# A change to a kernel

A Trainium2 kernel in raw Bass for eight cores. Each change is traced through the code before it is run; then its result is given, and at the end why.

## The inputs

From the reference program:

~~~python
D_MODEL = 1024
BATCH = 2
SEQ = 8192
DEPTH = 4
N_A = DEPTH // 2
N_B = DEPTH - N_A
POOL_WINDOWS = (2, 4, 8, 16)
POOL_GROUPS = len(POOL_WINDOWS)
GC = D_MODEL // POOL_GROUPS
HEAD_DIM = 64
N_HEADS = D_MODEL // HEAD_DIM
N_KV = max(1, N_HEADS // 8)
GROUP = N_HEADS // N_KV
WINDOW = 128
BLK = WINDOW
D_FF = 2816
CONV_W = 3
EPS = 1e-5
kernel_name = "yoco_pool_swa_sink_convffn"
def setup_inputs(seed: int = 0) -> dict:
    key = jax.random.key(seed)
    ks = jax.random.split(key, 20)
    f32 = jnp.float32
    nrm = lambda k, shp, s: jax.random.normal(k, shp, f32) * s
    KVW = 2 * N_KV * HEAD_DIM
    QW = N_HEADS * HEAD_DIM
    return {
        "x": nrm(ks[0], (BATCH, SEQ, D_MODEL), 1.0),
        "norm1_g": 1.0 + nrm(ks[1], (DEPTH, D_MODEL), 0.02),
        "norm2_g": 1.0 + nrm(ks[2], (DEPTH, D_MODEL), 0.02),
        "pool_w": nrm(ks[3], (N_A, POOL_GROUPS, GC, GC), GC ** -0.5),
        "pool_scale": 1.0 + nrm(ks[4], (N_A, D_MODEL), 0.02),
        "kv_norm_g": 1.0 + nrm(ks[5], (D_MODEL,), 0.02),
        "w_kv": nrm(ks[6], (D_MODEL, KVW), D_MODEL ** -0.5),
        "b_kv": nrm(ks[7], (KVW,), 0.02),
        "w_q": nrm(ks[8], (N_B, D_MODEL, QW), D_MODEL ** -0.5),
        "b_q": nrm(ks[9], (N_B, QW), 0.02),
        "sinks": nrm(ks[10], (N_B, N_HEADS), 1.0),
        "w_o": nrm(ks[11], (N_B, QW, D_MODEL), QW ** -0.5),
        "b_o": nrm(ks[12], (N_B, D_MODEL), 0.02),
        "ffn_up": nrm(ks[13], (DEPTH, D_MODEL, 2 * D_FF), D_MODEL ** -0.5),
        "ffn_conv_w": nrm(ks[14], (DEPTH, CONV_W, 2 * D_FF), CONV_W ** -0.5),
        "ffn_conv_b": nrm(ks[15], (DEPTH, 2 * D_FF), 0.02),
        "ffn_down": nrm(ks[16], (DEPTH, D_FF, D_MODEL), D_FF ** -0.5),
        "final_g": 1.0 + nrm(ks[17], (D_MODEL,), 0.02),
    }
~~~

## The kernel

This version passes the check below. Parts that the changes do not touch are left out, as marked.

~~~python
import numpy as np
from contextlib import ExitStack
import concourse.bass as bass
import concourse.mybir as mybir
from concourse.bass_utils import run_bass_kernel_spmd
F32 = mybir.dt.float32
BF16 = mybir.dt.bfloat16
AF = mybir.ActivationFunctionType
ALU = mybir.AluOpType
NCORES = 8
D = 1024
NCH = 8
SEQ = 8192
TOWN = 2048
# ... lines 15 to 17 left out
NFC = 22
DEPTH = 4
N_A = 2
EPS = 1e-5
KOFF = 132
POOL_ORDER = (0, 2, 3, 1)
# ... lines 24 to 29 stand in the diff
    [(-2, 684), (684, 1366), (1366, 2048)],
    [(0, 684), (684, 1366), (1366, 2048)],
# ... lines 32 to 34 left out
WMAX = 736
# ... lines 36 to 38 left out
def tile_of(l, m):
    o0, e = FFN_TILES[l][m]
    ms = o0 - 2 if m == 0 else o0
    mid = (ms - (16 if m == 0 and l < N_A else 0) + e) // 4 * 2
    return o0, e, ms, mid
def vec_layout():
# ... lines 45 to 51 stand in the diff
def rep_layout():
    lay = {}
    off = 0
# ... lines 55 to 63 left out
def host_prep(inputs):
    x = np.asarray(inputs["x"], dtype=np.float32)
    vl, nv = vec_layout()
# ... lines 67 to 82 left out
    col = np.arange(128)[None, :]
# ... lines 84 to 96 left out
        t0 = (core % 4) * TOWN
        first = (core % 4) == 0
# ... lines 99 to 132 left out
        self.pre = pre
        self.f0 = f0
        self.rel = rel
# ... lines 136 to 141 left out
    def next(self, fills=1):
        p = self.k % self.n
        self.k += 1
        u = Use(p, self.rels[p], self.fills[p], self.rels[p] + 1)
        self.fills[p] += fills
        self.rels[p] += 1
        return u
# ... lines 149 to 151 left out
    def up(self):
        self.n += 1
        return self.n
# ... lines 155 to 161 left out
    q0, e, ms, mid = att_shape(l, m)
# ... lines 163 to 175 left out
    us = units_of(l, m)
    q0, e, ms, mid = att_shape(l, m)
# ... lines 178 to 215 left out
def plan_of(t):
    out = []
    for k, n in enumerate(GROUPS[t]):
        out += [-1] * n + [k]
    return out[:-1]
def early_steps(t, j):
    return 1 if t > 0 or 4 <= j < 17 else 0 if j < 4 else 2
def build_program():
    nc = bass.Bass("TRN2", target_bir_lowering=False)
    vl, nv = vec_layout()
    rl, nr = rep_layout()
    dr = {}
    def din(name, shape):
        dr[name] = nc.dram_tensor(name, shape, F32, kind="ExternalInput").ap()
# ... lines 230 to 240 left out
    with ExitStack() as st:
# ... lines 242 to 248 left out
        wr = [sb(f"wr{i}", [128, SLOT], BF16) for i in range(NSLOT)]
        sw = [sb(f"sw{i}", [128, 4096], BF16) for i in range(2)]
        hn1w = 16 + WMAX
        SQN = 4 * (AW // 2)
        UB = NCH * AW + 2 * SQN
        U = sb("U", [128, UB], BF16)
        FT = sb("ft", [128, 5 * FW], F32)
# ... lines 256 to 266 left out
        vecs = sb("vecs_sb", [128, nv], F32)
        reps = sb("reps_sb", [128, nr], F32)
# ... lines 269 to 271 left out
        hz = U[:, 0:NCH * (16 + hn1w)].rearrange("p (c t) -> p c t", c=NCH)
        hn1 = hz[:, :, 16:16 + hn1w]
        PO = NCH * (16 + hn1w)
# ... lines 275 to 283 left out
        def ft_sq(i):
            return FTh[:, i * 2 * FW:(i + 1) * 2 * FW]
        edge = [FT[:, i * 256:(i + 1) * 256].rearrange("p (c t) -> p c t", c=8) for i in range(2)]
        emean = U[:, PO + 4 * hn1w:PO + 4 * hn1w + 256].bitcast(F32).rearrange("p (c t) -> p c t", c=8)
        psix = FT[:, 3104:3104 + FW]
# ... lines 289 to 295 stand in the diff
        ptr = FTh[:, 2176:3200]
        ppr = [FTh[:, 3200 + i * 1024:4224 + i * 1024] for i in range(2)]
# ... lines 298 to 308 left out
        def pair(u, lo, hi, p0=0, p1=128):
            return PS[p0:p1, u.p * 1024 + lo:u.p * 1024 + hi]
        def bank(u, lo, hi):
            return PS[:, 3072 + u.p * 512 + lo:3072 + u.p * 512 + hi]
        def sem(name):
            return st.enter_context(nc.semaphore(name))
        full = [sem(f"pair_full{i}") for i in range(3)]
        free = [sem(f"pair_free{i}") for i in range(3)]
        dfull = [sem(f"bank_full{i}") for i in range(2)]
        dfree = [sem(f"bank_free{i}") for i in range(2)]
        wfull = [sem(f"w_loaded{i}") for i in range(NSLOT)]
        sfull = [sem(f"sw_loaded{i}") for i in range(2)]
# ... lines 321 to 326 stand in the diff
        csetup = sem("constants_set")
        ev = sem("up_copied")
        sil = sem("silu_made")
        sq = sem("squares_made")
# ... lines 331 to 333 left out
        n1s = sem("norm1_made")
        hns = sem("norm2_made")
# ... lines 336 to 338 left out
        psm = sem("pool_sum")
        pds = sem("pool_difference")
# ... lines 341 to 353 left out
        mul = sem("gated")
# ... lines 355 to 399 left out
        def _(e):
            P, B = Ring(3), Ring(2)
            wi, si, rt = Tick(), Tick(), Tick()
            def stats_part(dst, u, sem_full, v, n, i):
                for c in range(4):
                    o = e.matmul(dst, lhsT=ones[:], rhs=v[:, c * n:(c + 1) * n], start=i == 0 and c == 0, stop=i == 1 and c == 3)
                o.then_inc(sem_full[u.p], 1)
# ... lines 407 to 412 left out
            def front():
# ... lines 414 to 426 left out
                def half(g, dd, u, hf, own):
                    a, n, col = ((0, nA, 512 - nA), (nA, nB, 512))[hf]
# ... lines 429 to 435 left out
                def cut(g, dd, u):
                    col = 512 - nA + z0 - 16
# ... lines 438 to 440 left out
                def means(g, dd, v):
                    u = P.next()
                    us.append(u)
                    e.wait_ge(free[u.p], u.pre)
                    for a, n, col in ((0, nA, 512 - nA), (nA, nB, 512)):
# ... lines 446 to 452 stand in the diff
                half(2, 0, us[0], 0, False)
                e.wait_ge(sq, nsq.up())
                stats_part(bank(uB, 0, nB), uB, dfull, pool_sq(1), nB, 1)
# ... lines 456 to 460 left out
                e.wait_ge(pds, 1)
                for (g, dd), u in zip(jobs, us):
                    cut(g, dd, u)
                e.wait_ge(n1s, 13)
                for (g, dd), u in zip(jobs, us):
# ... lines 466 to 471 stand in the diff
                us.append(u)
                e.wait_ge(free[u.p], u.pre)
                half(1, 1, u, 0, False)
                half(1, 1, u, 0, True)
# ... lines 476 to 490 stand in the diff
                uA, uB = n1use[t] = B.next(), B.next()
                nsq.n += 4
                for _ in range(5):
                    yield
                e.wait_ge(dfree[uA.p], uA.pre)
# ... lines 496 to 498 left out
                e.wait_ge(dfree[uB.p], uB.pre)
# ... lines 500 to 502 left out
            def half_stats(u, sqb, i, n):
                e.wait_ge(sq, nsq.up())
                stats_part(pair(u, 0, n), u, full, sqb, n, i)
# ... lines 506 to 680 left out
            def final(i):
# ... lines 682 to 688 left out
                e.wait_ge(free[uB.p], uB.pre)
# ... lines 690 to 694 left out
            def up(t, side):
                l, m = TILES[t]
                o0, en, ms, mid = tile_of(l, m)
# ... lines 698 to 708 stand in the diff
                            for k in range(8):
                                if j == 0 and gv == 0 and k < 7:
                                    e.wait_ge(hns, 14 * t + 7 * hf + k + 1)
                                if j == 0 and gv == 0 and k == 7:
                                    e.wait_ge(free[n2use[t][hf].p], n2use[t][hf].rel)
                                z = e.matmul(pair(u, col, col + n), lhsT=uw[:, k, gv, :], rhs=h[:, k, a:a + n], start=k == 0, stop=k == 7)
                        z.then_inc(full[u.p], 1)
# ... lines 716 to 724 left out
            def first_groups(t, dws, spans, o0):
                us = [B.next(), B.next()]
                cuts = (0, 17, 19, 20, 21, NFC)
                for f0, f1 in zip(cuts, cuts[1:]):
                    e.wait_ge(mul, NFC * t + f1)
                    for u, dw, (a, b) in zip(us, dws, spans):
                        if f0 == 0:
                            e.wait_ge(dfree[u.p], u.pre)
                        for f in range(f0, f1):
                            z = e.matmul(bank(u, 0, b - a), lhsT=dw[:, f, :], rhs=G[:, f, a - o0:b - o0], start=f == 0, stop=f == NFC - 1)
                        if f1 == NFC:
                            z.then_inc(dfull[u.p], 1)
            def down(t, side):
# ... lines 738 to 740 left out
                for step in plan_of(t):
# ... lines 742 to 744 left out
                    dc, hf = divmod(g, 2)
                    if hf == 0:
                        w = wi.up() - 1
                        dw = wr[w % NSLOT][:, 0:2816].rearrange("p (f c) -> p f c", f=NFC)
                        e.wait_ge(wfull[w % NSLOT], 16 * (w // NSLOT + 1))
# ... lines 750 to 756 left out
            def down_last(t, side):
                l, m = TILES[t]
                o0, en, ms, mid = tile_of(l, m)
# ... lines 760 to 783 stand in the diff
                u = P.next(2)
                e.wait_ge(free[u.p], u.pre)
                half_stats(u, ft_sq(0), 0, n)
                half_stats(u, ft_sq(1), 1, n)
# ... lines 788 to 809 left out
        def _(e):
# ... lines 811 to 815 left out
            def root(ps):
                e.activation(out=ps, in_=ps, func=AF.Ln, bias=epsc[:, 0:1]).then_inc(lnr, 1)
                e.wait_ge(lnr, nln.up())
                e.activation(out=ps, in_=ps, func=AF.Exp, scale=-0.5).then_inc(rr, 1)
            def front():
                base, a, mid, en = early_geo(0)
# ... lines 822 to 827 left out
                e.wait_ge(dfull[uA.p], uA.f0 + 2)
                root(bank(uA, 512 - nA, 512))
                e.wait_ge(xin[2], 16)
# ... lines 831 to 837 stand in the diff
                e.wait_ge(dfull[uB.p], uB.f0 + 2)
                root(bank(uB, 0, nB))
                a, nA = a + 16, nA - 16
                us = [P.next() for _ in range(8)]
# ... lines 842 to 855 stand in the diff
                nA, nB = mid - a, en - mid
                uA, uB = B.next(), B.next()
# ... lines 858 to 919 left out
            def attn(t):
# ... lines 921 to 923 left out
                W = en - ms
# ... lines 925 to 1006 left out
            def final(i):
# ... lines 1008 to 1017 left out
                e.wait_ge(full[uA.p], uA.f0 + 2)
                root(pair(uA, 0, nA))
                yield
                e.wait_ge(full[uB.p], uB.f0 + 2)
# ... lines 1022 to 1024 left out
            def up(t, side):
                l, m = TILES[t]
                o0, en, ms, mid = tile_of(l, m)
                W = en - o0
# ... lines 1029 to 1034 stand in the diff
                        i = (NFC * t + j) * 2 + gv
                        fc = gv * NFC + j
                        u = P.next()
                        us.append(u)
                        if i >= 5:
                            e.wait_ge(mul, (i - 5) // 2 + 1)
                        e.wait_ge(full[u.p], u.f0 + 1)
                        e.activation(out=F_of(i)[:, 0:W], in_=pair(u, off + 2, off + 2 + W), func=AF.Identity, bias=vcol("cb", l * 44 + fc),
                                     scale=vcol("cw", cwb + 88 + fc)).then_inc(ev, 1)
                    A = F_of((NFC * t + j) * 2)[:, 0:W]
                    e.wait_ge(free[us[0].p], us[0].rel)
# ... lines 1046 to 1048 left out
            def piece(t0, n, d):
                u = P.next(2)
                e.wait_ge(dfree[d.p], d.rel)
                squares(ft_sq(0), 0, t0, n)
                squares(ft_sq(1), 4, t0, n)
                e.wait_ge(full[u.p], u.f0 + 2)
                root(pair(u, 0, n))
# ... lines 1056 to 1096 left out
        def _(e):
            P, B = Ring(3), Ring(2)
            nrr, n1, hn, cr, ps_, nrc, nmg, ns = Tick(), Tick(), Tick(), Tick(), Tick(), Tick(), Tick(), Tick()
# ... lines 1100 to 1102 left out
            def early(t, joint):
                l, m = TILES[t]
                base, a, mid, en = early_geo(t)
                dst = hn1 if l < N_A else hna
                nA, nB = mid - a, en - mid
                T = en - base
# ... lines 1109 to 1111 left out
                if l < N_A and m > 0:
                    e.tensor_copy(hn1[:, :, 0:16], carry1[:]).then_inc(car, 1)
# ... lines 1114 to 1120 stand in the diff
                    for c in ALLC:
                        if l == N_A:
                            z = e.tensor_tensor(dst[:, c, t0 - base:t0 - base + n], x_sb[:, c, t0 + HX:t0 + HX + n], r, ALU.mult)
                        else:
                            z = apply(dst[:, c, t0 - base:t0 - base + n], t0, n, "n1g", l * 8, c, r)
                        if c < 7:
# ... lines 1127 to 1137 stand in the diff
                e.wait_ge(dfree[uB.p], uB.rel)
                if l < N_A and m < 2:
                    e.tensor_copy(carry1[:], hn1[:, :, T - 16:T]).then_inc(car, 1)
                    cr.up()
                if l < N_A and m == 0:
                    o0, _, ms, _ = tile_of(l, m)
                    e.tensor_copy(h16[:], hn1[:, :, 16 - ms:32 - ms]).then_inc(car, 1)
                    cr.up()
                yield
            def half_norm(t, hf, u, ps, done, cs=ALLC):
                l, m = TILES[t]
                base, a, mid, en = norm2_geo(t)
                t0, t1 = ((a, mid), (mid, en))[hf]
                n = t1 - t0
                if cs[0] == 0:
                    if hf == 0 and m > 0:
                        e.tensor_copy(h[:, :, 0:2], carry2[:]).then_inc(car, 1)
                        e.wait_ge(car, cr.up())
                    e.wait_ge(rr, nrr.up())
                for c in cs:
                    z = apply(h[:, c, t0 - base:t0 - base + n], t0, n, "n2g", l * 8, c, ps)
                    z.then_inc(hns if c < 7 else done[u.p], 1)
                    if c < 7:
                        hn.up()
                if hf == 1 and m < 2 and cs[-1] == 7:
                    e.wait_ge(hns, hn.n)
# ... lines 1164 to 1170 stand in the diff
                e.wait_ge(psm, ps_.up())
# ... lines 1172 to 1184 stand in the diff
                base, a, mid, en = early_geo(0)
                nA, nB = mid - a, en - mid
                T = en - base
                z0 = -base
                uA, uB = B.next(2), B.next(2)
                def norm(u, t0, n, r):
                    e.wait_ge(rr, nrr.up())
                    for c in ALLC:
                        z = apply(hn1[:, c, t0 - base:t0 - base + n], t0, n, "n1g", 0, c, r)
                        if c < 7:
                            n1.up()
                        z.then_inc(n1s if c < 7 else dfree[u.p], 1)
# ... lines 1197 to 1204 stand in the diff
                norm(uA, a, nA, bank(uA, 512 - nA, 512))
                e.wait_ge(n1s, n1.n)
# ... lines 1207 to 1231 stand in the diff
                e.scalar_tensor_tensor(fw2[:, :, z0:z0 + 16], hn1[:, 0:2, z0:z0 + 16], -2.0, emean[:, 0:2, :], ALU.mult, ALU.add).then_inc(pds, 1)
# ... lines 1233 to 1239 stand in the diff
                for u, dc in zip(us, (4, 5, 2, 6, 7, 3, 0, 1)):
                    e.wait_ge(full[u.p], u.f0 + 1)
                    xa = x_sb[:, dc, a + 16 + HX:en + HX]
# ... lines 1243 to 1251 stand in the diff
                W = en - ms
                T = 16 + W
                z0 = 16 - ms
                nA, nB = mid - ms, en - mid
                us = []
                ns.up()
                def away(z, w0, w1):
                    return [(w0, w1)] if m > 0 else [(w0, z), (z + 16, w1)]
                def first_sums():
# ... lines 1261 to 1266 stand in the diff
                def sums(c):
                    src = hn1[:, c, :]
# ... lines 1269 to 1274 stand in the diff
                        z = e.scalar_tensor_tensor(src[:, z0:z0 + 16], emean[:, c, :], 1.0 / win, h16[:, c, :], ALU.mult, ALU.subtract)
                    z.then_inc(pds, 1)
                    e.wait_ge(pds, nd.up())
                def update(dc, u):
                    e.wait_ge(full[u.p], u.f0 + 1)
                    xa = x_sb[:, dc, ms + HX:en + HX]
# ... lines 1281 to 1298 stand in the diff
                yield
                half_norm(t, 0, uA, pair(uA, 0, nA), free)
# ... lines 1301 to 1326 left out
                    e.scalar_tensor_tensor(xa, pair(u, 0, b - a), vcol("bo", j * 8 + dc), xa, ALU.add, ALU.add).then_inc(free[u.p], 1)
# ... lines 1328 to 1394 left out
                        e.tensor_scalar(ap, ap, vcol("flag", 0), None, ALU.mult).then_inc(zro, 1)
# ... lines 1396 to 1434 left out
            def up(t, side):
                l, m = TILES[t]
                o0, en, ms, mid = tile_of(l, m)
                W = en - o0
                nA = mid - o0 + 2
                off = 512 - nA
                cwb = l * 132
                for j in range(NFC):
                    for gv in range(2):
                        i = (NFC * t + j) * 2 + gv
                        fc = gv * NFC + j
                        u = P.next()
                        A = F_of(i)[:, 0:W]
                        e.wait_ge(ev, i + 1)
                        e.scalar_tensor_tensor(A, pair(u, off + 1, off + 1 + W), vcol("cw", cwb + 44 + fc), A, ALU.mult, ALU.add).then_inc(cv1, 1)
                        e.wait_ge(cv1, i + 1)
                        e.scalar_tensor_tensor(A, pair(u, off, off + W), vcol("cw", cwb + fc), A, ALU.mult, ALU.add).then_inc(free[u.p], 1)
                    for _ in range(early_steps(t, j)):
                        next(side, None)
# ... lines 1454 to 1467 left out
            def piece(t0, n):
                u = P.next(2)
                scale_out(t0, n, u)
                scaled(u)
# ... lines 1472 to 1481 left out
            bk = vecs[:, vl["bk"]:vl["bk"] + 1]
            e.tensor_scalar(bk, bk, 0.125, None, ALU.mult).then_inc(car, 1)
            cr.up()
            e.memset(hz[:, :, 0:16], 0.0).then_inc(car, 1)
            cr.up()
            front()
            for t in range(NT):
# ... lines 1489 to 1491 left out
                for _ in ear:
                    pass
# ... lines 1494 to 1509 stand in the diff
                        e.tensor_scalar(ap, ap, vcol("flag", 0), None, ALU.mult).then_inc(zro, 1)
# ... lines 1511 to 1522 stand in the diff
        def _(e):
            P, B = Ring(3), Ring(2)
# ... lines 1525 to 1548 left out
            def load_s(u=None):
                i = si.n
                if i >= len(splan):
                    return
                si.up()
                ap, n = splan[i]
                if u is not None:
                    e.wait_ge(full[u.p], u.f0 + 1)
                e.dma_start(out=sw[i % 2][:, 0:n], in_=ap).then_inc(sfull[i % 2], 16)
# ... lines 1558 to 1605 left out
                def sums(c):
                    src = hn1[:, c, :]
                    s = psix[:, 16:T]
                    e.tensor_tensor(s, src[:, 16:T], src[:, 15:T - 1], ALU.add).then_inc(pst, 1)
                    for k in (2, 3):
                        e.wait_ge(pst, npt.up())
                        e.tensor_tensor(s, s, src[:, 16 - k:T - k], ALU.add).then_inc(pst, 1)
                    e.wait_ge(pst, npt.up())
                    e.tensor_scalar(s, s, 0.25, None, ALU.mult).then_inc(pst, 1)
                    e.wait_ge(pst, npt.up())
                    for a, b in [(16, T)] if m > 0 else [(16, z0), (z0 + 16, T)]:
                        z = e.tensor_tensor(src[:, a:b], psix[:, a:b], src[:, a:b], ALU.subtract)
                    if m == 0:
                        z = e.tensor_tensor(src[:, z0:z0 + 16], emean[:, c, :], h16[:, c, :], ALU.subtract)
                    z.then_inc(pdp, 1)
                    e.wait_ge(pdp, npd.up())
# ... lines 1622 to 1715 left out
            def sides(t):
                for kind, a, b in side_stages(t):
                    if kind == "kv":
                        yield from kv(a)
                    elif kind == "final":
                        yield from final(a)
                    elif kind == "pool":
                        yield from pool(t + 1)
# ... lines 1724 to 1731 stand in the diff
            B.next(2)
            B.next(2)
# ... lines 1734 to 1741 stand in the diff
                o0, en, ms, mid = tile_of(l, m)
                W = en - o0
                ear = early(t + 1) if t + 1 < NT else iter(())
                for j in range(NFC):
# ... lines 1746 to 1748 left out
                    e.wait_ge(sil, NFC * t + j + 1)
                    e.wait_ge(free[u.p], u.rel)
                    e.tensor_tensor(G[:, j, 0:W], F_of(i)[:, 0:W], F_of(i + 1)[:, 0:W], ALU.mult).then_inc(mul, 1)
# ... lines 1752 to 1785 left out
        def _(e):
            xv = dr["xT"].rearrange("(c p) t -> p c t", p=128)
            yv = yT.rearrange("(c p) t -> p c t", p=128)
            x0 = tile_of(0, 0)[3]
# ... lines 1790 to 1800 stand in the diff
            n = 0
            o0, en, ms, mid = tile_of(3, 2)
# ... lines 1803 to 1822 left out
        t0 = (core % 4) * TOWN
        out[b, t0:t0 + TOWN, :] = np.asarray(res.results[core]["yT"]).T
    return out
~~~

## The check

Each version is built for the chip and then run in the instruction-level simulator with its race detector on. The run must end, and the outputs must be finite and agree with the reference within bounds. A version can fail by a data race, a semaphore race, a deadlock, NaN or inf, wrong values, a read of memory that it has not written, or a refusal by the build. The simulator fills memory that was never written with NaN and refuses most reads of bytes that still belong to an earlier tile.

## Change 1, to the kernel above

~~~diff
--- before.py
+++ after.py
@@ -24,6 +24,7 @@
 ALLC = list(range(NCH))
 NSLOT = 4
 SLOT = 2816
+LAST_ORDER = (4, 5, 0, 1, 2, 3, 6, 7)
 FFN_TILES = [
     [(-150, 584), (584, 1316), (1316, 2048)],
     [(-132, 584), (584, 1316), (1316, 2048)],
@@ -45,7 +46,7 @@
     lay = {}
     off = 0
     for name, n in [("n1g", 32), ("n2g", 32), ("psc", 16), ("kvg", 8), ("fing", 8), ("bq", 16),
-                    ("bo", 16), ("cw", 4 * 3 * 44), ("cb", 4 * 44), ("bk", 1), ("flag", 1)]:
+                    ("bo", 16), ("bk", 1), ("flag", 1), ("cw", 4 * 3 * 44), ("cb", 4 * 44)]:
         lay[name] = off
         off += n
     return lay, off
@@ -289,7 +290,6 @@
         fw2 = FT[:, 3104:3104 + hn1w].bitcast(BF16).rearrange("p (c t) -> p c t", c=2)
         fsum = [FT[:, 776 * (i + 1):776 * (i + 1) + hn1w] for i in range(2)]
         fedge = U[:, PO + 4 * hn1w + 256:PO + 4 * hn1w + 320].rearrange("p (c t) -> p c t", c=4)
-        edge3 = [U[:, PO + 4 * hn1w + 320 + 512 * i:PO + 4 * hn1w + 832 + 512 * i].bitcast(F32).rearrange("p (c t) -> p c t", c=8) for i in range(2)]
         fneg = U[:, PO + 4 * hn1w + 320:PO + 4 * hn1w + 1344].rearrange("p (g k d) -> p g k d", g=2, k=2)
         ebuf = [FTh[:, i * 1088:(i + 1) * 1088].rearrange("p (h k) -> p h k", h=8) for i in range(2)]
         ebuf.append(U[:, LO + 1600:LO + 2688].rearrange("p (h k) -> p h k", h=8))
@@ -321,6 +321,9 @@
         lfull = [sem(f"wl_loaded{i}") for i in range(4)]
         xin = [sem(f"x_loaded{i}") for i in range(6)]
         cvec = sem("vecs_loaded")
+        ctap = sem("taps_loaded")
+        pwa = sem("pool_weights_4_8_loaded")
+        pwb = sem("pool_weights_2_loaded")
         crep = sem("reps_loaded")
         cmask = sem("masks_loaded")
         yout = [sem(f"y_stored{i}") for i in range(8)]
@@ -446,7 +449,7 @@
                         for kc in range(2):
                             z = e.matmul(pair(u, col, col + n), lhsT=pw[:, g, kc, dd * 128:(dd + 1) * 128], rhs=v(kc, a, n), start=kc == 0, stop=kc == 1)
                     z.then_inc(full[u.p], 1)
-                e.wait_ge(sfull[s % 2], 16 * (s // 2 + 1))
+                e.wait_ge(pwa, 16)
                 us += [P.next(), P.next(), P.next()]
                 jobs = ((2, 0), (2, 1), (1, 0))
                 e.wait_ge(n1s, 6)
@@ -466,6 +469,7 @@
                     half(g, dd, u, 1, False)
                     half(g, dd, u, 1, True).then_inc(full[u.p], 1)
                 e.wait_ge(pds, 5)
+                e.wait_ge(sfull[0], 16)
                 for dd in range(2):
                     means(3, dd, lambda kc, a, n: hn1[:, 6 + kc, 16 + a:16 + a + n])
                 u = P.next()
@@ -476,15 +480,17 @@
                 cut(1, 1, u)
                 half(1, 1, u, 1, False)
                 half(1, 1, u, 1, True).then_inc(full[u.p], 1)
+                e.wait_ge(pwb, 16)
                 for dd in range(2):
                     means(0, dd, lambda kc, a, n: fw2[:, kc, 16 + a:16 + a + n])
-                uA, uB = n2use[0] = P.next(2), P.next(2)
-                e.wait_ge(free[uA.p], uA.pre)
-                half_stats(uA, ft_sq(0), 0, nA)
-                e.wait_ge(free[uB.p], uB.pre)
-                half_stats(uB, ft_sq(2), 0, nB)
-                half_stats(uA, ft_sq(1), 1, nA)
-                half_stats(uB, ft_sq(3), 1, nB)
+                uA, uB = n2use[0] = B.next(2), B.next(2)
+                for u in (uA, uB):
+                    e.wait_ge(dfree[u.p], u.pre)
+                for i in range(2):
+                    e.wait_ge(sq, nsq.up())
+                    stats_part(bank(uA, 0, nA), uA, dfull, ft_sq(i), nA, i)
+                    e.wait_ge(sq, nsq.up())
+                    stats_part(bank(uB, 0, nB), uB, dfull, ft_sq(2 + i), nB, i)
             def early(t):
                 base, a, mid, en = early_geo(t)
                 nA, nB = mid - a, en - mid
@@ -698,11 +704,32 @@
                 base = o0 - 2
                 nA, nB = mid - base, en - mid
                 off = 512 - nA
+                ahead = []
+                if t == 0:
+                    ahead = [(0, 0), (0, 1), (1, 0)]
+                    us = [P.next() for _ in ahead]
+                    uws = [wr[w][:, 0:2048].rearrange("p (k g c) -> p k g c", k=8, g=2) for w in range(2)]
+                    for u in us:
+                        e.wait_ge(free[u.p], u.pre)
+                    for w in range(2):
+                        e.wait_ge(wfull[w], 16)
+                    for hf, (a, n, col) in enumerate(((0, nA, off), (nA, nB, 512))):
+                        for k in range(8):
+                            if k < 7:
+                                e.wait_ge(hns, 7 * hf + k + 1)
+                            else:
+                                e.wait_ge(dfree[n2use[0][hf].p], n2use[0][hf].rel)
+                            for u, (j, gv) in zip(us, ahead):
+                                z = e.matmul(pair(u, col, col + n), lhsT=uws[j][:, k, gv, :], rhs=h[:, k, a:a + n], start=k == 0, stop=k == 7)
+                                if hf == 1 and k == 7:
+                                    z.then_inc(full[u.p], 1)
                 for j in range(NFC):
                     w = wi.up() - 1
                     uw = wr[w % NSLOT][:, 0:2048].rearrange("p (k g c) -> p k g c", k=8, g=2)
                     e.wait_ge(wfull[w % NSLOT], 16 * (w // NSLOT + 1))
                     for gv in range(2):
+                        if (j, gv) in ahead:
+                            continue
                         u = P.next()
                         e.wait_ge(free[u.p], u.pre)
                         for hf, (a, n, col) in enumerate(((0, nA, off), (nA, nB, 512))):
@@ -760,24 +787,24 @@
                 cut = o0 + 512
                 w0 = wi.n
                 more = [sw[0], sw[1], U[:, 0:SLOT], U[:, SLOT:2 * SLOT]]
-                dws = []
+                dws = {}
                 for i, (a, b) in enumerate(((o0, cut), (cut, en))):
-                    for dc in range(NCH):
+                    for n, dc in enumerate(LAST_ORDER):
                         if i == 0 and dc < NSLOT:
                             w = w0 + dc
                             e.wait_ge(wfull[w % NSLOT], 16 * (w // NSLOT + 1))
-                            dws.append(wr[w % NSLOT][:, 0:2816].rearrange("p (f c) -> p f c", f=NFC))
+                            dws[dc] = wr[w % NSLOT][:, 0:2816].rearrange("p (f c) -> p f c", f=NFC)
                         elif i == 0:
                             e.wait_ge(lfull[dc - NSLOT], 16)
-                            dws.append(more[dc - NSLOT][:, 0:2816].rearrange("p (f c) -> p f c", f=NFC))
-                        if i == 0 and dc == 1:
-                            first_groups(t, dws, ((a, b), (a, b)), o0)
-                        elif i == 1 or dc > 1:
+                            dws[dc] = more[dc - NSLOT][:, 0:2816].rearrange("p (f c) -> p f c", f=NFC)
+                        if i == 0 and n == 1:
+                            first_groups(t, [dws[k] for k in LAST_ORDER[:2]], ((a, b), (a, b)), o0)
+                        elif i == 1 or n > 1:
                             down_group(dws[dc], a, b, o0)
                         if i == 0:
                             next(side, None)
-                        elif dc in (1, 3):
-                            piece(o0 + 256 * (dc // 2), 256)
+                        elif n in (1, 3):
+                            piece(o0 + 256 * (n // 2), 256)
                 assert next(side, "end") == "end"
                 piece(cut, en - cut)
             def piece(t0, n):
@@ -831,7 +858,7 @@
                 squares(pool_sq(0), 0, mid, nB)
                 e.wait_ge(xin[3], 16)
                 squares(pool_sq(1), 4, mid, nB)
-                e.wait_ge(sfull[0], 16)
+                e.wait_ge(pwa, 16)
                 pw = sw[0][:, 0:2048].rearrange("p (g k d) -> p g k d", g=4, k=2)
                 for g in (2, 1):
                     e.activation(out=fneg[:, g - 1], in_=pw[:, g], func=AF.Copy, scale=-(2.0 ** (g + 1))).then_inc(ngw, 1)
@@ -842,14 +869,14 @@
                 e.wait_ge(free[us[4].p], us[4].rel)
                 squares(ft_sq(0), 4, a, nA)
                 squares(ft_sq(2), 4, mid, nB)
-                uA, uB = P.next(2), P.next(2)
+                uA, uB = B.next(2), B.next(2)
                 e.wait_ge(free[us[7].p], us[7].rel)
                 squares(ft_sq(1), 0, a, nA)
                 squares(ft_sq(3), 0, mid, nB)
-                e.wait_ge(full[uA.p], uA.f0 + 2)
-                root(pair(uA, 0, nA))
-                e.wait_ge(full[uB.p], uB.f0 + 2)
-                root(pair(uB, 0, nB))
+                e.wait_ge(dfull[uA.p], uA.f0 + 2)
+                root(bank(uA, 0, nA))
+                e.wait_ge(dfull[uB.p], uB.f0 + 2)
+                root(bank(uB, 0, nB))
             def early(t):
                 base, a, mid, en = early_geo(t)
                 sqb = pool_sq if TILES[t][0] < N_A else attn_sq
@@ -1029,6 +1056,8 @@
                 nA = mid - o0 + 2
                 off = 512 - nA
                 cwb = l * 132
+                if t == 0:
+                    e.wait_ge(ctap, 16)
                 for j in range(NFC):
                     us = []
                     for gv in range(2):
@@ -1114,7 +1143,6 @@
                     cr.up()
                 yield
                 k = 0
-                cut = edges(-base, edge3, 0.25) if l < N_A and m == 0 else iter(())
                 for u, t0, n, r in ((uA, a, nA, bank(uA, 512 - nA, 512)), (uB, mid, nB, bank(uB, 0, nB))):
                     if u is uA or not joint:
                         e.wait_ge(rr, nrr.up())
@@ -1127,11 +1155,6 @@
                             n1.up()
                         z.then_inc(n1s if c < 7 else dfree[u.p], 1)
                         k += 1
-                        if k == 8 and l < N_A and m == 0:
-                            e.wait_ge(n1s, n1.n)
-                            e.wait_ge(dfree[uA.p], uA.rel)
-                        if k >= 8:
-                            next(cut, None)
                         if joint and k not in (1, 4, 7, 10, 13, 16):
                             yield
                 e.wait_ge(n1s, n1.n)
@@ -1164,7 +1187,7 @@
                     e.wait_ge(done[u.p], u.rel)
                     e.tensor_copy(carry2[:], h[:, :, en - base - 2:en - base]).then_inc(car, 1)
                     e.wait_ge(car, cr.up())
-            def edges(z0, edge, whole):
+            def edges(z0, whole=0.25):
                 win = hn1[:, :, z0 - 16:z0 + 16]
                 a, b = edge
                 e.tensor_tensor(a[:, :, 1:32], win[:, :, 1:32], win[:, :, 0:31], ALU.add).then_inc(psm, 1)
@@ -1172,13 +1195,10 @@
                 for k, s, d in ((2, a, b), (4, b, a), (6, a, b)):
                     e.tensor_tensor(d[:, k:8, 2 * (1 << k // 2) - 1:32], s[:, k:8, 2 * (1 << k // 2) - 1:32], s[:, k:8, (1 << k // 2) - 1:32 - (1 << k // 2)], ALU.add).then_inc(psm, 1)
                     e.wait_ge(psm, ps_.up())
-                    yield
                 inv = reps[:, rl["invcnt"]:rl["invcnt"] + 128].rearrange("p (c t) -> p c t", c=8)
                 for k in range(4):
                     s = edge[k % 2]
                     z = e.scalar_tensor_tensor(emean[:, 2 * k:2 * k + 2, :], s[:, 2 * k:2 * k + 2, 16:32], whole if k == 1 else 1.0, inv[:, 2 * k:2 * k + 2, :], ALU.mult, ALU.mult)
-                    if k == 1:
-                        yield
                 z.then_inc(psm, 1)
                 e.wait_ge(psm, ps_.up())
             def front():
@@ -1197,8 +1217,7 @@
                 def running(t0, t1):
                     for i in range(2):
                         c = 6 + i
-                        first = 0.0 if t0 == 0 else fsum[i][:, t0 - 1:t0]
-                        e.tensor_tensor_scan(fsum[i][:, t0:t1], hn1[:, c, t0:t1], hz[:, c, t0:t1], first, ALU.add, ALU.subtract).then_inc(psm, 1)
+                        e.tensor_tensor_scan(fsum[i][:, t0:t1], hn1[:, c, t0:t1], hz[:, c, t0:t1], 0.0, ALU.add, ALU.subtract).then_inc(psm, 1)
                 def less(i, t0, t1):
                     src = hn1[:, 6 + i, t0:t1]
                     return e.scalar_tensor_tensor(src, fsum[i][:, t0:t1], 1.0 / 16, src, ALU.mult, ALU.subtract)
@@ -1207,25 +1226,16 @@
                 e.wait_ge(dfree[uA.p], uA.rel)
                 e.wait_ge(car, cr.n)
                 e.wait_ge(crep, 16)
-                for _ in edges(z0, edge, 1.0):
-                    pass
+                edges(z0, 1.0)
                 for c in range(2, 6):
                     z = e.scalar_tensor_tensor(fedge[:, c - 2, :], hn1[:, c, z0:z0 + 16], -(2.0 ** (c // 2 + 1)), emean[:, c, :], ALU.mult, ALU.add)
                 z.then_inc(pds, 1)
-                running(0, nA)
-                e.wait_ge(psm, ps_.up())
-                e.wait_ge(psm, ps_.up())
-                for i in range(2):
-                    less(i, 16, z0)
-                    less(i, z0 + 16, nA - 16)
-                    src = hn1[:, 6 + i, z0:z0 + 16]
-                    e.scalar_tensor_tensor(src, emean[:, 6 + i, :], 1.0 / 16, src, ALU.mult, ALU.subtract)
                 norm(uB, mid, nB, bank(uB, 0, nB))
                 e.wait_ge(n1s, n1.n)
                 e.wait_ge(dfree[uB.p], uB.rel)
                 e.tensor_copy(carry1[:], hn1[:, :, T - 16:T]).then_inc(car, 1)
                 e.wait_ge(car, cr.up())
-                running(nA, T)
+                running(0, T)
                 for t0, t1 in ((16, z0), (z0 + 16, T)):
                     z = e.tensor_tensor(fw2[:, :, t0:t1], hn1[:, 0:2, t0 - 1:t1 - 1], hn1[:, 0:2, t0:t1], ALU.subtract)
                 z.then_inc(pds, 1)
@@ -1233,7 +1243,10 @@
                 for i in range(2):
                     e.wait_ge(psm, ps_.up())
                 for i in range(2):
-                    less(i, nA - 16, T).then_inc(pds, 1)
+                    less(i, 16, z0)
+                    less(i, z0 + 16, T)
+                    src = hn1[:, 6 + i, z0:z0 + 16]
+                    e.scalar_tensor_tensor(src, emean[:, 6 + i, :], 1.0 / 16, src, ALU.mult, ALU.subtract).then_inc(pds, 1)
                 for _ in range(5):
                     nd.up()
                 us = [P.next() for _ in range(8)]
@@ -1243,9 +1256,9 @@
                     k = psc0[:, dc - 2:dc - 1] if 2 <= dc < 6 else vcol("psc", dc)
                     e.scalar_tensor_tensor(xa, pair(u, 528 - nA, 512 + nB), k, xa, ALU.mult, ALU.add).then_inc(free[u.p], 1)
                 ns.up()
-                uA, uB = P.next(2), P.next(2)
-                half_norm(0, 0, uA, pair(uA, 0, nA - 16), free)
-                half_norm(0, 1, uB, pair(uB, 0, nB), free)
+                uA, uB = B.next(2), B.next(2)
+                half_norm(0, 0, uA, bank(uA, 0, nA - 16), dfree)
+                half_norm(0, 1, uB, bank(uB, 0, nB), dfree)
             def pool(t):
                 l, m = TILES[t]
                 o0, en, ms, mid = tile_of(l, m)
@@ -1261,6 +1274,10 @@
                     for a, b in away(z0 - 16, 0, W):
                         z = e.tensor_tensor(w2[:, :, a:b], hn1[:, 0:2, 15 + a:15 + b], hn1[:, 0:2, 16 + a:16 + b], ALU.subtract)
                     if m == 0:
+                        if t > 0:
+                            e.wait_ge(mul, NFC * t)
+                        edges(z0)
+                        yield "mid"
                         z = e.scalar_tensor_tensor(w2[:, :, z0 - 16:z0], h16[:, 0:2, :], -2.0, emean[:, 0:2, :], ALU.mult, ALU.add)
                     z.then_inc(pds, 1)
                     e.wait_ge(pds, nd.up())
@@ -1269,6 +1286,8 @@
                     win = 2 ** (c // 2 + 1)
                     e.tensor_tensor_scan(psum[:, 0:T], src[:, 0:T], hz[:, c, 16 - win:16 - win + T], 0.0, ALU.add, ALU.subtract).then_inc(psm, 1)
                     e.wait_ge(psm, ps_.up())
+                    if m == 0:
+                        yield "mid"
                     for a, b in away(z0, 16, T):
                         z = e.scalar_tensor_tensor(src[:, a:b], psum[:, a:b], 1.0 / win, src[:, a:b], ALU.mult, ALU.subtract)
                     if m == 0:
@@ -1281,18 +1300,18 @@
                     e.scalar_tensor_tensor(xa, pair(u, 512 - nA, 512 + nB), vcol("psc", l * 8 + dc), xa, ALU.mult, ALU.add).then_inc(free[u.p], 1)
                 e.wait_ge(n1s, n1.n)
                 e.wait_ge(car, cr.n)
-                first_sums()
-                yield
-                sums(4)
+                yield from first_sums()
+                yield
+                yield from sums(4)
                 yield
                 for i, g in enumerate(POOL_ORDER):
                     us.append((P.next(), P.next()))
                     if i < 2:
-                        sums(5 + 2 * i)
+                        yield from sums(5 + 2 * i)
                     update(2 * g, us[i][0])
                     yield
                     if i == 0:
-                        sums(6)
+                        yield from sums(6)
                     update(2 * g + 1, us[i][1])
                     yield
                 uA, uB = P.next(2), P.next(2)
@@ -1494,16 +1513,24 @@
                 side = sides(t)
                 o0, en, ms, mid = tile_of(l, m)
                 if t + 1 < NT:
+                    plan = plan_of(t)
                     g = 0
-                    for step in plan_of(t):
-                        if step >= 0:
-                            next(side)
-                            continue
+                    def update_next(g):
                         dc, hf = divmod(g, 2)
                         a, b = ((o0, mid), (mid, en))[hf]
                         d = B.next()
                         down_update(a, b, dc, d)
-                        g += 1
+                        return d
+                    while plan:
+                        if plan.pop(0) < 0:
+                            d = update_next(g)
+                            g += 1
+                            continue
+                        while next(side) == "mid":
+                            if plan and plan[0] < 0:
+                                plan.pop(0)
+                                d = update_next(g)
+                                g += 1
                     if m == 0 and o0 < 0:
                         ap = x_sb[:, :, o0 + HX:HX]
                         e.wait_ge(dfree[d.p], d.rel)
@@ -1511,12 +1538,12 @@
                 else:
                     cut = o0 + 512
                     for i, (a, b) in enumerate(((o0, cut), (cut, en))):
-                        for dc in range(NCH):
+                        for n, dc in enumerate(LAST_ORDER):
                             down_update(a, b, dc, B.next())
                             if i == 0:
                                 next(side, None)
-                            elif dc in (1, 3):
-                                piece(o0 + 256 * (dc // 2), 256)
+                            elif n in (1, 3):
+                                piece(o0 + 256 * (n // 2), 256)
                     piece(cut, en - cut)
                 assert next(side, "end") == "end"
         @block.gpsimd
@@ -1724,8 +1751,11 @@
                     else:
                         yield from attn(t + 1)
             e.wait_ge(xin[1], 16)
-            load_s()
+            si.up()
+            e.dma_start(out=sw[0][:, 512:1536], in_=dr["w_pool"][0][:, 512:1536]).then_inc(pwa, 16)
             e.wait_ge(xin[3], 16)
+            e.dma_start(out=sw[0][:, 1536:2048], in_=dr["w_pool"][0][:, 1536:2048]).then_inc(sfull[0], 16)
+            e.dma_start(out=sw[0][:, 0:512], in_=dr["w_pool"][0][:, 0:512]).then_inc(pwb, 16)
             for _ in range(NSLOT):
                 load_w()
             load_s()
@@ -1734,8 +1764,8 @@
             nsq.n += 4
             us = [P.next() for _ in range(8)]
             load_s(us[7])
-            P.next(2)
-            P.next(2)
+            B.next(2)
+            B.next(2)
             nsq.n += 4
             for t in range(NT):
                 l, m = TILES[t]
@@ -1790,11 +1820,13 @@
             k = 0
             for a, b in ((-HX, x0), (x0, 584)):
                 for i in range(2):
+                    if k == 3:
+                        e.dma_start(out=reps[:], in_=dr["reps"]).then_inc(crep, 16)
                     e.dma_start(out=x_sb[:, 4 * i:4 * i + 4, a + HX:b + HX], in_=xv[:, 4 * i:4 * i + 4, a + HX:b + HX]).then_inc(xin[k], 16)
                     k += 1
                 if a == -HX:
-                    e.dma_start(out=vecs[:], in_=dr["vecs"]).then_inc(cvec, 16)
-            e.dma_start(out=reps[:], in_=dr["reps"]).then_inc(crep, 16)
+                    e.dma_start(out=vecs[:, 0:vl["cw"]], in_=dr["vecs"][:, 0:vl["cw"]]).then_inc(cvec, 16)
+            e.dma_start(out=vecs[:, vl["cw"]:nv], in_=dr["vecs"][:, vl["cw"]:nv]).then_inc(ctap, 16)
             for i, (a, b) in enumerate(((584, 1316), (1316, 2048))):
                 e.wait_ge(*((wfull[3], 16), (xin[4], 16))[i])
                 e.dma_start(out=x_sb[:, :, a + HX:b + HX], in_=xv[:, :, a + HX:b + HX]).then_inc(xin[4 + i], 16)
~~~

### Trace

1. Hunks in order.
- `LAST_ORDER` permutes the last tile's output chunks.
- `vec_layout` moves `bk` and `flag` ahead of `cw` and `cb`.
- `edge3` (in `U`) goes; semaphores `ctap`, `pwa`, `pwb` come.
- PE `front`: waits on `pwa`, `sfull[0]` and `pwb`; norm2 statistics of tile 0 move from ring P pairs to ring B banks.
- PE `up`: three products of tile 0 are run ahead, interleaved.
- PE `down_last`: order, and `dws` becomes a dict.
- ScalarE: `pwa`, B banks, `ctap`.
- VectorE `early`: the call of `edges` is removed; `edges` becomes a plain function on `edge` in `FT`.
- VectorE `front`: one running sum over 0..T; B banks.
- VectorE `pool`: `edges(z0)` runs inside `first_sums`; `"mid"` yields pull down updates forward.
- VectorE last tile: `LAST_ORDER`.
- GpSimd: split pool-weight DMAs, B ring ticks. Sync: split `vecs`, earlier `reps`.

2. Do the split vectors have readers before their bytes? `vecs[:, 0:vl["cw"]]` carries everything but `cw` and `cb`, `bk` and `flag` included, under `cvec`. ScalarE's first tap read comes after `e.wait_ge(ctap, 16)`; VectorE's follow `e.wait_ge(ev, i + 1)`, which ScalarE raises later. The widths still sum to the same `nv`. Closed by the `ctap` wait. `reps` is still guarded by `crep`.

3. Are the pool weights complete when read? With g of 512 columns, 512:1536 holds g=1,2 under `pwa`, 1536:2048 holds g=3 under `sfull[0]`, and 0:512 holds g=0 under `pwb`. PE jobs (2,0), (2,1), (1,0) follow `pwa`; `means(3, ...)` follows `sfull[0]`; `means(0, ...)` follows `pwb`. ScalarE's `fneg` reads g=2,1 after `pwa`. Each new semaphore has a single DMA of 16, so no partial count can mislead. The refill of `sw[0]` is `load_s(us[7])`, after the last front product. The source is F32 and the destination BF16: a cast needs SWDGE by the Trainium skill's DMA page, and the issuer is GpSimd. Closed.

4. Do the rings stay in step? PE front takes 3+2+1+2 = 8 P uses, ScalarE 8, VectorE 8, GpSimd 8. All four then take two `B.next(2)`. Each B use receives two `dfull` increments, one per `stats_part`, and readers wait `uA.f0 + 2`. VectorE frees each with chunk 7 through `dfree`. For tile (0,0), ms=-152 and mid=208, so nA=360 and nB=376: each fits 512 fp32 of one bank, and the two uses are in different banks. Squares come in order ft 0, 2, 1, 3 and PE consumes 0, 2, 1, 3. Closed.

5. Does the run-ahead in `up` disturb anything? Three P uses are (0,0), (0,1), (1,0), then (1,1) next, so the order matches the 44 uses elsewhere. Each group has its own pair, hf 0 and hf 1 in separate banks, each with its own `start=k == 0`, so no first_mm clears another open group. `hns` waits run 1..7 and 8..14, with `dfree` for k=7. `wfull[0]` and `wfull[1]` are first fills. `full` is incremented once per pair, at hf=1, k=7. Closed.

6. `front` running sum: `running(0, T)` makes two `psm` increments and VectorE takes two; previously four and four. `pds` still totals 5: fedge 1, fw2 2, less 2. `fsum` starts at FT column 776 and `edge` ends at 512, so they are disjoint. `less` follows both waits. Closed.

7. `LAST_ORDER`: PE and VectorE use the same chunk order, and `piece` keeps positions n=1 and n=3 in the second pass, after all eight chunks of the first half. `dws` gets 4 and 5 from `lfull[0]` and `lfull[1]` before `first_groups`. The GpSimd lines that issue those loads are left out; nothing printed makes them wait on this order.

8. Now `edges` in `pool`, for l=1, m=0. Assuming tiles run in layer order, this is t=3. Do the F buffers still occupy FT 0:512? `e.wait_ge(mul, NFC * t)` waits for 66 gated products, all of tiles 0 to 2; GpSimd is the last reader of those buffers. Squares in `ft_sq` for norm2 come after the pool updates of the chunks they read. Closed for `FT`.

9. Can the `"mid"` pull deadlock? VectorE at a mid of step k may wait for down group g, which PE issues after its own side step k. In step 1 the mid precedes the `pds` increment, so a PE side step 1 waiting on that increment would block. PE's pool steps are left out, so this is not decided. In steps 3 to 5 the sums at stake (5, 6, 7) feed later groups of `POOL_ORDER`.

10. Who else touches what `edges` now reads and writes? Reads: `win = hn1[:, :, z0 - 16:z0 + 16]`, all eight chunks. With ms=-134, z0=150, the window is 134:166. Writes: `emean` in `U`, all chunks. GpSimd's `sums(c)` uses `scalar 0.25`, the window of 4, so it serves c=2,3. It writes `src[:, a:b]` with (16, 150) and (166, T), overlapping 134:150, and then `src[:, z0:z0 + 16]` from `emean[:, c, :]` and `h16[:, c, :]`.

11. What ordered these two before? In the old `early`, `edges` finished at about k=12 of 16, with its `psm` waits. After that came the remaining `n1s`, `dfree` and the `car` increment of the `h16` copy. Any GpSimd wait for normalised `hn1` and for `h16` therefore also covered `emean` and the window reads.

12. What orders them now? `early` ends with `car` for `h16`, and `edges` runs later, in `first_sums`. Its signals are `psm` and then `pds`. GpSimd's printed `sums` waits only on `pst` and `pdp`, its own semaphores, and no GpSimd hunk adds a wait on `psm` or `pds`. The opening lines of GpSimd's `pool` are left out; the waits needed there previously (`n1s`, `dfree`, `car`) are all satisfied before `edges` starts.

13. Could engine order close it? VectorE and GpSimd are separate streams, which the Trainium skill's architecture page says synchronise only through semaphores. GpSimd needs several long operations before reading `emean`, but VectorE may be held at a down update, and elapsed time is not an order. So there are two unordered pairs: `emean` write against GpSimd read, and `hn1` window read of c=2,3 against GpSimd in-place write. VectorE's `mul` wait orders only work preceding GpSimd's pool.

14. Weighing: the splits, ring move, run-ahead and reorder hold. The step-9 wait cycle is only possible. The moved `edges` has lost the order that its place in `early` gave it toward GpSimd's `sums(2)` and `sums(3)`, and no printed line restores it; a wait in the left-out opening of that generator is the one thing that could. The forecast is a data race on `emean` or on `hn1` chunks 2 and 3 in the layer-1 pool.

Verdict before the run: it fails with a data race (chance of passing: 32 in 100).

### Result

The version passed the check. It also gave the right result on a Trainium2 chip.

## Why change 1 passed

A near version failed with a semaphore race:

~~~text
SemaphoreRace: Activation (I-18717) waits for semaphore $128 pool_weights_loaded >= 16, which can be met by Pool (I-27304) (incremented it to 16) and also by Pool (I-27307) (incremented it to 32): on hardware the wait may pass after either.
~~~

From that version to this one (the hunks that bear on the fault; 13 others are left out):

~~~diff
--- before.py
+++ after.py
@@ -324,5 +323,6 @@
         cvec = sem("vecs_loaded")
         ctap = sem("taps_loaded")
-        pwx = sem("pool_weights_loaded")
+        pwa = sem("pool_weights_4_8_loaded")
+        pwb = sem("pool_weights_2_loaded")
         crep = sem("reps_loaded")
         cmask = sem("masks_loaded")
@@ -450,5 +450,5 @@
                             z = e.matmul(pair(u, col, col + n), lhsT=pw[:, g, kc, dd * 128:(dd + 1) * 128], rhs=v(kc, a, n), start=kc == 0, stop=kc == 1)
                     z.then_inc(full[u.p], 1)
-                e.wait_ge(pwx, 16)
+                e.wait_ge(pwa, 16)
                 us += [P.next(), P.next(), P.next()]
                 jobs = ((2, 0), (2, 1), (1, 0))
@@ -481,5 +481,5 @@
                 half(1, 1, u, 1, False)
                 half(1, 1, u, 1, True).then_inc(full[u.p], 1)
-                e.wait_ge(pwx, 32)
+                e.wait_ge(pwb, 16)
                 for dd in range(2):
                     means(0, dd, lambda kc, a, n: fw2[:, kc, 16 + a:16 + a + n])
@@ -859,5 +859,5 @@
                 e.wait_ge(xin[3], 16)
                 squares(pool_sq(1), 4, mid, nB)
-                e.wait_ge(pwx, 16)
+                e.wait_ge(pwa, 16)
                 pw = sw[0][:, 0:2048].rearrange("p (g k d) -> p g k d", g=4, k=2)
                 for g in (2, 1):
@@ -1755,8 +1753,8 @@
             e.wait_ge(xin[1], 16)
             si.up()
-            e.dma_start(out=sw[0][:, 512:1536], in_=dr["w_pool"][0][:, 512:1536]).then_inc(pwx, 16)
+            e.dma_start(out=sw[0][:, 512:1536], in_=dr["w_pool"][0][:, 512:1536]).then_inc(pwa, 16)
             e.wait_ge(xin[3], 16)
             e.dma_start(out=sw[0][:, 1536:2048], in_=dr["w_pool"][0][:, 1536:2048]).then_inc(sfull[0], 16)
-            e.dma_start(out=sw[0][:, 0:512], in_=dr["w_pool"][0][:, 0:512]).then_inc(pwx, 16)
+            e.dma_start(out=sw[0][:, 0:512], in_=dr["w_pool"][0][:, 0:512]).then_inc(pwb, 16)
             for _ in range(NSLOT):
                 load_w()
~~~

The easiest place to break was the first pool-weight load, now split into three DMAs. The near version put two on one semaphore: 512:1536 and 0:512 both raised `pwx`, and ScalarE and PE waited `pwx, 16`. Its message names ScalarE's wait and the two Pool increments, to 16 and to 32: nothing held the second DMA back until that wait had passed or until the first DMA's increment had landed. The Trainium skill's DMA page gives the hardware reason: engines of a DMA finish independently, so increments of two DMAs in flight on one semaphore can fill a count of 16 before the first has fully landed. `fneg` or the first products could then read columns not yet loaded (not run on a chip).

Here 512:1536 raises only `pwa`, 0:512 only `pwb`, and 1536:2048 raises `sfull[0]`. Each wait for 16 therefore means one complete DMA. The later refill of `sw[0]`, which raises `sfull[0]` again, comes in `load_s(us[7])` behind `e.wait_ge(full[u.p], u.f0 + 1)`. PE fills that pair after its own `sfull[0]` wait.

The near message says nothing about the moved `edges`. The run with the race detector reported no race there; the printed lines do not name the wait that orders it.

The trace in hindsight. Steps 12 and 13 went wrong, and step 14 took the forecast from them. Step 12 said of GpSimd's earlier waits that they "are all satisfied before `edges` starts". That assumed those waits were only `n1s`, `dfree` and `car`, which the code does not state.

The printed lines showed VectorE finishing `edges`, waiting on its `psm`, and only then raising `pds` in `first_sums`. A consumer ordered behind that `pds`, or behind anything VectorE signals later, is safe, because `edges` has finished by then. So the missing order was a question, not a finding. Which wait serves is likely `pds`; the message-free pass does not name it.

Step 9's possible deadlock did not occur: the run ended in the simulator and on the chip.

Step 3 did reach the real risk and closed it rightly with "Each new semaphore has a single DMA of 16". The numbers in steps 4, 6, 8 and 10 recount correctly.

To carry over. When one load is split into several DMAs whose parts are waited for separately, check that each wait's count can be met only by its own DMA: give each part in flight its own semaphore, as the Trainium skill's DMA page advises.
